# A change to a kernel

A Trainium2 kernel in Tile. Each change is traced through the code before it is run; then its result is given, and at the end why.

## The inputs

From the reference program:

~~~python
D_MODEL = 2048
BATCH = 1
SEQ = 256
DEPTH = 2
N_META = 16
N_A_LAYERS = DEPTH // 2
N_B_LAYERS = DEPTH - N_A_LAYERS
D_RNN = 5 * D_MODEL // 4
N_GATE_BLOCKS = 16
GATE_BLOCK = D_RNN // N_GATE_BLOCKS
CONV_WIDTH = 4
LRU_C = 8.0
HEAD_DIM = 128
N_DIFF_HEADS = D_MODEL // (2 * HEAD_DIM)
QK_WIDTH = 2 * N_DIFF_HEADS * HEAD_DIM
V_WIDTH = N_DIFF_HEADS * 2 * HEAD_DIM
D_FF = 4 * D_MODEL
ROPE_THETA = 10000.0
Q_BLOCK = 128
NORM_EPS = 1e-6
SUBLN_EPS = 1e-5
kernel_name = "yoco_rglru_diffattn_hybrid"
_drawn_inputs = setup_inputs
def setup_inputs(seed: int = 0) -> dict:
    key = jax.random.key(seed)
    ks = jax.random.split(key, 24)
    f32 = jnp.float32
    def nrm(k, shape, fan_in):
        return jax.random.normal(k, shape, f32) * (fan_in ** -0.5)
    def gain(k, shape):
        return 1.0 + 0.05 * jax.random.normal(k, shape, f32)
    u = jax.random.uniform(ks[10], (N_A_LAYERS, D_RNN), f32, minval=0.9, maxval=0.999)
    a0 = u ** (1.0 / LRU_C)
    a_lambda = jnp.log(a0) - jnp.log1p(-a0)
    return {
        "x": jax.random.normal(ks[0], (BATCH, SEQ, D_MODEL), f32),
        "meta_tokens": jax.random.normal(ks[1], (N_META, D_MODEL), f32),
        "a_norm_g": gain(ks[2], (N_A_LAYERS, D_MODEL)),
        "a_w_in": nrm(ks[3], (N_A_LAYERS, D_MODEL, 2 * D_RNN), D_MODEL),
        "a_conv_w": nrm(ks[4], (N_A_LAYERS, CONV_WIDTH, D_RNN), CONV_WIDTH),
        "a_conv_b": 0.02 * jax.random.normal(ks[5], (N_A_LAYERS, D_RNN), f32),
        "a_w_r": nrm(ks[6], (N_A_LAYERS, N_GATE_BLOCKS, GATE_BLOCK, GATE_BLOCK), GATE_BLOCK),
        "a_b_r": 0.02 * jax.random.normal(ks[7], (N_A_LAYERS, D_RNN), f32),
        "a_w_i": nrm(ks[8], (N_A_LAYERS, N_GATE_BLOCKS, GATE_BLOCK, GATE_BLOCK), GATE_BLOCK),
        "a_b_i": 0.02 * jax.random.normal(ks[9], (N_A_LAYERS, D_RNN), f32),
        "a_lambda": a_lambda,
        "a_w_out": nrm(ks[11], (N_A_LAYERS, D_RNN, D_MODEL), D_RNN),
        "kv_norm_g": gain(ks[12], (D_MODEL,)),
        "w_kv": nrm(ks[13], (D_MODEL, QK_WIDTH + V_WIDTH), D_MODEL),
        "b_norm_g": gain(ks[14], (N_B_LAYERS, D_MODEL)),
        "b_w_q": nrm(ks[15], (N_B_LAYERS, D_MODEL, QK_WIDTH), D_MODEL),
        "b_lambda": 0.1 * jax.random.normal(ks[16], (N_B_LAYERS, 4, HEAD_DIM), f32),
        "b_subln_g": gain(ks[17], (N_B_LAYERS, 2 * HEAD_DIM)),
        "b_w_o": nrm(ks[18], (N_B_LAYERS, V_WIDTH, D_MODEL), V_WIDTH),
        "mlp_norm_g": gain(ks[19], (DEPTH, D_MODEL)),
        "mlp_w1": nrm(ks[20], (DEPTH, D_MODEL, D_FF), D_MODEL),
        "mlp_w2": nrm(ks[21], (DEPTH, D_FF, D_MODEL), D_FF),
        "final_norm_g": gain(ks[22], (D_MODEL,)),
    }
def setup_inputs(seed=0):
    import zlib
    import numpy as np
    out = dict(_drawn_inputs(seed))
    spreads = {}
    factors = {'a_b_r': 8.0, 'a_b_i': 8.0, 'kv_norm_g': 2.716, 'b_norm_g': 6.325, 'b_subln_g': 3.041}
    for name, (base, spread) in spreads.items():
        noise = np.random.default_rng([zlib.crc32(name.encode()), seed]).standard_normal(out[name].shape)
        drawn = base * np.exp(spread * noise) if base else spread * noise
        out[name] = __import__('jax').numpy.asarray(drawn.astype(out[name].dtype))
    for name, factor in factors.items():
        out[name] = (out[name] * factor).astype(out[name].dtype)
    return out
~~~

## The kernel

This version passes the check below.

~~~python
import math
from contextlib import ExitStack
import numpy as np
import concourse.bass as bass
import concourse.tile as tile
from concourse import mybir
from concourse._compat import with_exitstack
from concourse.masks import make_identity
F32 = mybir.dt.float32
F32R = mybir.dt.float32r
AF = mybir.ActivationFunctionType
ALU = mybir.AluOpType
AX = mybir.AxisListType
PSUM = bass.MemoryType.PSUM
P = 128
D = 2048
SEQ = 256
NM = 16
T = NM + SEQ
KT = D // P
DR = 2560
RT = DR // P
FF = 8192
NH = 8
HD = 128
NG = 4
GW = NG * P
EPS = 1e-6
SUB_EPS = 1e-5
LAMBDA_INIT = 0.8 - 0.6 * math.exp(-0.3 * 1)
NEG = -1.0e30
FCH = 8
NF = FF // (FCH * P)
GELU_C = math.sqrt(2.0 / math.pi)
WBUFS = 3
AHEAD = 2
WARM = 10
GO = [0, 0, 1, 2, 3]
GN = [2, 3, 3, 3, 2]
GC = [0, 256, 640, 1024, 1408]
GWIDTH = 1664
@with_exitstack
def trunk(ctx: ExitStack, tc: tile.TileContext, a: dict, out: bass.AP):
    nc = tc.nc
    const = ctx.enter_context(tc.tile_pool(name="const", bufs=1))
    wp = ctx.enter_context(tc.tile_pool(name="wp", bufs=WBUFS))
    up = ctx.enter_context(tc.tile_pool(name="up", bufs=2 * KT))
    gps = ctx.enter_context(tc.tile_pool(name="gps", bufs=5, space=PSUM))
    mps = ctx.enter_context(tc.tile_pool(name="mps", bufs=3, space=PSUM))
    ctx.enter_context(tc.manual_schedule())
    def f32(ap):
        return ap.bitcast(F32)
    def act_tile(name):
        return up.tile([P, 2, T], F32R, tag="u", name=name)
    def acc_tile():
        return gps.tile([P, 512], F32, tag="acc", name="acc")
    def misc_tile():
        return mps.tile([P, 512], F32, tag="misc", name="misc")
    ones = const.tile([P, P], F32, name="ones")
    nc.gpsimd.memset(ones, 1.0)
    ident = const.tile([P, P], F32, name="ident")
    make_identity(nc, ident)
    eps = const.tile([P, 1], F32, name="eps")
    nc.gpsimd.memset(eps, EPS)
    sub_eps = const.tile([P, 1], F32, name="sub_eps")
    nc.gpsimd.memset(sub_eps, SUB_EPS)
    hT = const.tile([P, KT, T], F32, name="hT")
    rs = const.tile([P, T], F32, name="rs")
    ssum = const.tile([P, T], F32, name="ssum")
    cosr = const.tile([P, T], F32, name="cosr")
    sinr = const.tile([P, T], F32, name="sinr")
    sp = const.tile([P, 2, RT], F32, name="sp")
    par = [const.tile([P, P], F32, name=f"par{i}") for i in range(4)]
    stage = []
    where = {}
    rows = [0, 0, 0, 0]
    def param(s, name, src, n, queue=None):
        (queue or nc.gpsimd).dma_start(stage[s][rows[s] : rows[s] + n, :], src.rearrange("(r p) -> r p", p=P))
        where[name] = (s, rows[s])
        rows[s] += n
    def col(name, i=0):
        s, r = where[name]
        return par[s][:, r + i : r + i + 1]
    def cols(name, n, i=0):
        s, r = where[name]
        return par[s][:, r + i : r + i + n]
    def place_params(s):
        pt = misc_tile()
        nc.tensor.transpose(pt[:, : rows[s]], stage[s][: rows[s], :], ident[: rows[s], : rows[s]])
        nc.vector.tensor_copy(out=par[s][:, : rows[s]], in_=pt[:, : rows[s]])
    w_in, w_out, w_kv, w_q, w_o = a["a_w_in"][0], a["a_w_out"][0], a["w_kv"], a["b_w_q"][0], a["b_w_o"][0]
    w1s, w2s = [[a[name][i] for i in range(2)] for name in ("mlp_w1", "mlp_w2")]
    plan = []
    def plan_gemm(w, nk, k_base, n0):
        plan.extend((w, k_base + k0, n0) for k0 in range(0, nk, 4))
    def plan_mlp(layer):
        def first(f):
            for i in range(FCH // NG):
                plan_gemm(w1s[layer], KT, 0, f * FCH * P + i * GW)
        first(0)
        for f in range(NF):
            if f + 1 < NF:
                first(f + 1)
            for i in range(NG):
                plan_gemm(w2s[layer], FCH, f * FCH, i * GW)
    RNN_ORDER = (("x", 0), ("x", 1), ("g", 0), ("x", 2), ("g", 1), ("x", 3), ("g", 2), ("x", 4), ("g", 3), ("g", 4))
    for what, i in RNN_ORDER:
        plan_gemm(w_in, KT, 0, (DR if what == "x" else 0) + i * GW)
    for i in range(NG):
        plan_gemm(w_out, RT, 0, i * GW)
    plan_mlp(0)
    for i in range(NG):
        plan_gemm(w_q, KT, 0, i * GW)
    for i in range(NG):
        plan_gemm(w_kv, KT, 0, i * GW)
        plan_gemm(w_kv, KT, 0, D + i * GW)
    for i in range(NG):
        plan_gemm(w_o, KT, 0, i * GW)
    plan_mlp(1)
    loads, splits, used = [], [], [0]
    def load_next(parts=1):
        if len(loads) == len(plan):
            return
        w, k0, n0 = plan[len(loads)]
        wt = wp.tile([P, 4, GW], F32, tag="w", name="wt")
        for q in range(parts):
            lo, hi = q * 4 // parts, (q + 1) * 4 // parts
            nc.sync.dma_start(
                wt[:, lo:hi, :],
                w[(k0 + lo) * P : (k0 + hi) * P, n0 : n0 + GW].rearrange("(kt p) n -> p kt n", p=P),
            )
        loads.append(wt)
    def split_next():
        h = len(splits)
        if h == 2 * len(plan):
            return
        src = loads[h // 2][:, 2 * (h % 2) : 2 * (h % 2) + 2, :]
        wh = wp.tile([P, 2, GW], F32R, tag="wh", name="wh")
        wl = wp.tile([P, 2, GW], F32R, tag="wl", name="wl")
        nc.scalar.copy(out=wh, in_=src)
        nc.vector.tensor_tensor(out=wl, in0=src, in1=f32(wh), op=ALU.subtract)
        splits.append((wh, wl))
        if h % 2:
            load_next()
    def gemm(w, xs, n, k_base, n0, evac, side=()):
        accs = [acc_tile()[:, :n] for _ in range(NG)]
        nk = len(xs)
        for i in range(nk // 2):
            h = used[0]
            assert plan[h // 2][1:] == (k_base + 4 * (i // 2), n0) and plan[h // 2][0] is w
            while len(splits) < min(h + 1 + AHEAD, 2 * len(plan)):
                split_next()
            wh, wl = splits[h]
            used[0] += 1
            for j in range(NG):
                for kk in range(2):
                    k = 2 * i + kk
                    o = accs[j]
                    js = slice(j * P, (j + 1) * P)
                    x = xs[k]
                    nc.tensor.matmul(o, lhsT=wh[:, kk, js], rhs=x[:, 0, :n], start=k == 0, stop=False)
                    nc.tensor.matmul(o, lhsT=wh[:, kk, js], rhs=x[:, 1, :n], start=False, stop=False)
                    nc.tensor.matmul(o, lhsT=wl[:, kk, js], rhs=x[:, 0, :n], start=False, stop=k == nk - 1)
            if i < len(side):
                for f in side[i]:
                    f()
        evac(accs)
    def split_into(dsts, srcs, n):
        for dst, src in zip(dsts, srcs):
            nc.scalar.copy(out=dst[:, 0, :n], in_=src)
        for dst, src in zip(dsts, srcs):
            nc.vector.tensor_tensor(out=dst[:, 1, :n], in0=src, in1=f32(dst[:, 0, :n]), op=ALU.subtract)
    def scaled_inputs(ks, g, c0):
        n = T - c0
        us = [act_tile("u") for _ in ks]
        for u, k in zip(us, ks):
            nc.scalar.activation(out=u[:, 0, :n], in_=hT[:, k, c0:], func=AF.Copy, scale=col(g, k))
        for u, k in zip(us, ks):
            nc.vector.scalar_tensor_tensor(
                out=u[:, 1, :n], in0=hT[:, k, c0:], scalar=col(g, k), in1=f32(u[:, 0, :n]),
                op0=ALU.mult, op1=ALU.subtract,
            )
        return us
    def add_squares(pool, ks, c0):
        sqs = []
        for k in ks:
            sq = ssum if k == 0 else pool.tile([P, T], F32, tag="sq", name="sq", bufs=4)
            nc.scalar.activation(out=sq[:, c0:], in_=hT[:, k, c0:], func=AF.Square)
            sqs.append(sq)
        for k, sq in zip(ks, sqs):
            if k:
                nc.gpsimd.tensor_tensor(out=ssum[:, c0:], in0=ssum[:, c0:], in1=sq[:, c0:], op=ALU.add)
    def norm_scale(c0):
        pt = misc_tile()
        nc.tensor.matmul(pt[:, : T - c0], lhsT=ones, rhs=ssum[:, c0:], start=True, stop=True)
        nc.scalar.activation(out=rs[:, c0:], in_=pt[:, : T - c0], func=AF.Sqrt, scale=1.0 / D, bias=eps)
        nc.vector.reciprocal(out=rs[:, c0:], in_=rs[:, c0:])
    layer_a = ExitStack()
    gp = layer_a.enter_context(tc.tile_pool(name="gp", bufs=1))
    gstage = gp.tile([P, GWIDTH], F32, name="gstage")
    gh = gp.tile([P, GWIDTH], F32R, name="gh")
    gl = gp.tile([P, GWIDTH], F32R, name="gl")
    xps = [gp.tile([P, T + 3], F32, name=f"xp{i}") for i in range(4)]
    def load_gate(g, which):
        src = a[("a_w_r", "a_w_i")[which]][0]
        for b in range(4):
            lo = 160 * b
            while lo < 160 * (b + 1):
                i = lo // P
                hi = min(160 * (b + 1), (i + 1) * P)
                c = GC[i] + 160 * b - P * GO[i]
                nc.sync.dma_start(
                    gstage[lo - i * P : hi - i * P, c : c + 160], src[4 * g + b, lo - 160 * b : hi - 160 * b, :]
                )
                lo = hi
    with ExitStack() as ph:
        def row(name):
            return rp.tile([P, T], F32, tag="row", name=name, bufs=26)
        xr, xs, ge, gs, ys, gate, yt = {}, {}, {}, {}, {}, {}, []
        us = []
        inp = ExitStack()
        xin = inp.enter_context(tc.tile_pool(name="xin", bufs=4))
        tmp = inp.enter_context(tc.tile_pool(name="tmp0", bufs=1))
        stage += [tmp.tile([P, P], F32, name=f"stage{i}") for i in range(4)]
        sq = tmp.tile([P, 2, 4], F32, name="sq")
        nc.gpsimd.memset(gstage, 0.0)
        for xp in xps:
            nc.gpsimd.memset(xp[:, 0:3], 0.0)
        warm = misc_tile()
        for i in range(WARM):
            nc.tensor.matmul(warm[:, :P], lhsT=ones, rhs=ones, start=True, stop=True)
        param(3, "a_norm", a["a_norm_g"][0], KT, queue=nc.sync)
        xm = tmp.tile([NM, D], F32, name="xm")
        nc.sync.dma_start(xm, a["meta_tokens"])
        xts = []
        for c in range(KT // 4):
            cs = slice(c * GW, (c + 1) * GW)
            xt = xin.tile([P, 2, GW], F32, tag="xt", name="xt")
            nc.sync.dma_start(xt, a["x"][0][:, cs].rearrange("(t p) d -> p t d", p=P))
            xts.append(xt)
            if c == 0:
                load_next(parts=2)
        load_next()
        load_next()
        load_gate(0, 0)
        param(1, "conv_w", a["a_conv_w"][0].rearrange("j f -> (j f)"), 4 * RT)
        param(1, "conv_b", a["a_conv_b"][0], RT)
        param(1, "b_r", a["a_b_r"][0], RT)
        param(2, "b_i", a["a_b_i"][0], RT)
        param(2, "lam", a["a_lambda"][0], RT)
        param(0, "kv_norm", a["kv_norm_g"], KT)
        param(0, "b_norm", a["b_norm_g"][0], KT)
        param(0, "mlp0", a["mlp_norm_g"][0], KT)
        param(0, "mlp1", a["mlp_norm_g"][1], KT)
        param(0, "final", a["final_norm_g"], KT)
        param(0, "subln", a["b_subln_g"][0], 2)
        param(0, "b_lambda", a["b_lambda"][0].rearrange("i d -> (i d)"), 4)
        nc.gpsimd.dma_start(cosr, a["rope_cos"])
        nc.gpsimd.dma_start(sinr, a["rope_sin"])
        def turn_in(c):
            ks = range(4 * c, 4 * c + 4)
            pm = misc_tile()
            for j, k in enumerate(ks):
                nc.tensor.transpose(pm[:, j * P : j * P + NM], xm[:, k * P : (k + 1) * P], ident[:NM, :NM])
            nc.vector.tensor_copy(
                out=hT[:, 4 * c : 4 * c + 4, 0:NM], in_=pm.rearrange("p (j q) -> p j q", q=P)[:, :, :NM]
            )
            for t in range(2):
                pt = misc_tile()
                for j in range(4):
                    nc.tensor.transpose(pt[:, j * P : (j + 1) * P], xts[c][:, t, j * P : (j + 1) * P], ident)
                (nc.vector.tensor_copy, nc.scalar.copy)[t](
                    out=hT[:, 4 * c : 4 * c + 4, NM + t * P : NM + (t + 1) * P],
                    in_=pt.rearrange("p (j q) -> p j q", q=P),
                )
            us.extend(scaled_inputs(ks, "a_norm", 0))
        def token_squares(c):
            for t in range(2):
                junk = tmp.tile([P, GW], F32, tag="junk", name="junk", bufs=2)
                nc.scalar.activation(
                    out=junk, in_=xts[c][:, t, :], func=AF.Square, accum_out=sq[:, t, c : c + 1]
                )
        def first_scale():
            msq = tmp.tile([P, KT, NM], F32, name="msq")
            nc.scalar.activation(out=msq, in_=hT[:, :, 0:NM], func=AF.Square)
            ms = tmp.tile([P, NM], F32, name="ms")
            nc.vector.reduce_sum(out=ms, in_=msq.rearrange("p k t -> p t k"), axis=AX.X)
            one = tmp.tile([P, 2], F32, name="one")
            nc.vector.reduce_sum(out=one, in_=sq, axis=AX.X)
            pt = misc_tile()
            nc.tensor.matmul(pt[:, :NM], lhsT=ones, rhs=ms, start=True, stop=True)
            nc.scalar.activation(out=one, in_=one, func=AF.Sqrt, scale=1.0 / D, bias=eps)
            nc.scalar.activation(out=ms, in_=pt[:, :NM], func=AF.Sqrt, scale=1.0 / D, bias=eps)
            nc.vector.reciprocal(out=one, in_=one)
            nc.vector.reciprocal(out=rs[:, :NM], in_=ms)
            pt = misc_tile()
            for t in range(2):
                diag = tmp.tile([P, P], F32, name=f"diag{t}")
                nc.vector.tensor_scalar(
                    out=diag, in0=ident, scalar1=one[:, t : t + 1], scalar2=None, op0=ALU.mult
                )
                nc.tensor.matmul(pt[:, t * P : (t + 1) * P], lhsT=ones, rhs=diag, start=True, stop=True)
            nc.vector.tensor_copy(out=rs[:, NM:], in_=pt[:, :SEQ])
        def decay():
            lam = cols("lam", RT)
            lt = [rp.tile([P, RT], F32, name=f"lt{i}", bufs=1) for i in range(4)]
            nc.scalar.activation(out=lt[0], in_=lam, func=AF.Abs)
            nc.scalar.activation(out=lt[0], in_=lt[0], func=AF.Exp, scale=-1.0)
            nc.vector.tensor_scalar(out=lt[1], in0=lt[0], scalar1=2.0, scalar2=None, op0=ALU.add)
            nc.vector.reciprocal(out=lt[1], in_=lt[1])
            nc.vector.tensor_tensor(out=lt[1], in0=lt[0], in1=lt[1], op=ALU.mult)
            nc.vector.tensor_tensor(out=lt[2], in0=lt[1], in1=lt[1], op=ALU.mult)
            nc.vector.tensor_scalar(out=lt[3], in0=lt[2], scalar1=1.0 / 17, scalar2=None, op0=ALU.mult)
            for m in range(15, 1, -2):
                nc.vector.scalar_tensor_tensor(
                    out=lt[3], in0=lt[3], scalar=1.0 / m, in1=lt[2], op0=ALU.add, op1=ALU.mult
                )
            nc.vector.scalar_tensor_tensor(
                out=lt[3], in0=lt[3], scalar=1.0, in1=lt[1], op0=ALU.add, op1=ALU.mult
            )
            nc.vector.tensor_scalar(out=lt[0], in0=lam, scalar1=-1.0, scalar2=0.0, op0=ALU.mult, op1=ALU.max)
            nc.vector.scalar_tensor_tensor(
                out=lt[3], in0=lt[3], scalar=2.0, in1=lt[0], op0=ALU.mult, op1=ALU.add
            )
            nc.vector.tensor_scalar(out=sp[:, 0, :], in0=lt[3], scalar1=8.0, scalar2=None, op0=ALU.mult)
            nc.vector.tensor_scalar(out=sp[:, 1, :], in0=lt[3], scalar1=-8.0, scalar2=None, op0=ALU.mult)
        def evac_x(accs):
            for xp, acc in zip(xps, accs):
                nc.vector.tensor_tensor(out=xp[:, 3:], in0=acc, in1=rs, op=ALU.mult)
        def conv(base):
            for j in range(NG):
                t = base + j
                xr[t] = row("xr")
                nc.scalar.activation(
                    out=xr[t], in_=xps[j][:, 0:T], func=AF.Identity, scale=col("conv_w", t), bias=col("conv_b", t)
                )
            for j in range(NG):
                t = base + j
                for q in range(1, 4):
                    nc.vector.scalar_tensor_tensor(
                        out=xr[t], in0=xps[j][:, q : q + T], scalar=col("conv_w", q * RT + t), in1=xr[t],
                        op0=ALU.mult, op1=ALU.add,
                    )
        def split_x(ts):
            for t in ts:
                xs[t] = rp.tile([P, 2, T], F32R, tag="xs", name="xs", bufs=5)
            split_into([xs[t] for t in ts], [xr[t] for t in ts], T)
        def split_gate():
            nc.scalar.copy(out=gh, in_=gstage)
            nc.gpsimd.tensor_tensor(out=gl, in0=gstage, in1=f32(gh), op=ALU.subtract)
        def gates(g, which):
            bias = ("b_r", "b_i")[which]
            for j in range(5):
                pt = misc_tile()
                ins = [i for i in range(5) if GO[i] <= j < GO[i] + GN[i]]
                for i in ins:
                    c = GC[i] + (j - GO[i]) * P
                    x = xs[5 * g + i]
                    o = pt[:, :T]
                    nc.tensor.matmul(o, lhsT=gh[:, c : c + P], rhs=x[:, 0, :], start=i == ins[0], stop=False)
                    nc.tensor.matmul(o, lhsT=gh[:, c : c + P], rhs=x[:, 1, :], start=False, stop=False)
                    nc.tensor.matmul(o, lhsT=gl[:, c : c + P], rhs=x[:, 0, :], start=False, stop=i == ins[-1])
                s = row("gate")
                nc.scalar.activation(out=s, in_=pt[:, :T], func=AF.Sigmoid, bias=col(bias, 5 * g + j))
                gate[which, j] = s
        def gated_input(g):
            for j in range(5):
                nc.gpsimd.tensor_tensor(out=gate[1, j], in0=gate[1, j], in1=xr.pop(5 * g + j), op=ALU.mult)
        def powers(g, js):
            for j in js:
                t = 5 * g + j
                gate[2, j] = row("a")
                nc.scalar.activation(out=gate[2, j], in_=gate[0, j], func=AF.Exp, scale=sp[:, 1, t : t + 1])
                nc.scalar.activation(out=gate[0, j], in_=gate[0, j], func=AF.Tanh, scale=sp[:, 0, t : t + 1])
        def one_minus_square(js):
            a2 = {}
            for j in js:
                a2[j] = row("a2")
                nc.scalar.activation(out=a2[j], in_=gate[2, j], func=AF.Square)
            for j in js:
                nc.vector.scalar_tensor_tensor(
                    out=gate[0, j], in0=a2[j], scalar=1.0, in1=gate[0, j], op0=ALU.add, op1=ALU.mult
                )
        def roots():
            for j in range(5):
                nc.scalar.activation(out=gate[0, j], in_=gate[0, j], func=AF.Sqrt)
            for j in range(5):
                nc.gpsimd.tensor_tensor(out=gate[1, j], in0=gate[0, j], in1=gate[1, j], op=ALU.mult)
        def scan(g):
            for j in range(5):
                nc.vector.tensor_tensor_scan(
                    out=gate[0, j], data0=gate[2, j], data1=gate[1, j], initial=0.0, op0=ALU.mult, op1=ALU.add
                )
                ys[5 * g + j] = gate[0, j]
        def evac_g(base):
            def evac(accs):
                for j, acc in enumerate(accs):
                    ge[base + j] = row("ge")
                    nc.vector.tensor_tensor(out=ge[base + j], in0=acc, in1=rs, op=ALU.mult)
            return evac
        def gelu_in(base):
            for t in range(base, base + NG):
                gs[t] = row("gs")
                nc.scalar.activation(out=gs[t], in_=ge[t], func=AF.Square)
            for t in range(base, base + NG):
                nc.vector.tensor_scalar(
                    out=gs[t], in0=gs[t], scalar1=0.044715, scalar2=1.0, op0=ALU.mult, op1=ALU.add
                )
            for t in range(base, base + NG):
                nc.gpsimd.tensor_tensor(out=gs[t], in0=gs[t], in1=ge[t], op=ALU.mult)
        def gelu_out(base):
            for t in range(base, base + NG):
                nc.scalar.activation(out=gs[t], in_=gs[t], func=AF.Tanh, scale=GELU_C)
            for t in range(base, base + NG):
                nc.vector.scalar_tensor_tensor(
                    out=ge[t], in0=gs.pop(t), scalar=1.0, in1=ge[t], op0=ALU.add, op1=ALU.mult
                )
        def finish(upto):
            ts = range(len(yt), upto)
            for t in ts:
                nc.vector.scalar_tensor_tensor(
                    out=ge[t], in0=ys.pop(t), scalar=0.5, in1=ge[t], op0=ALU.mult, op1=ALU.mult
                )
            new = [act_tile("y") for _ in ts]
            split_into(new, [ge.pop(t) for t in ts], T)
            yt.extend(new)
        def do(f, *args):
            return lambda: f(*args)
        def gemm_x(i, side):
            gemm(w_in, us, T, 0, DR + i * GW, evac_x, side)
        def gemm_g(i, side):
            gemm(w_in, us, T, 0, i * GW, evac_g(NG * i), side)
        place_params(3)
        turn_in(0)
        us.extend([None] * 12)
        del us[4:]
        class Lazy(list):
            def __len__(self):
                return KT
        us = Lazy(us)
        gemm_x(0, [
            [do(turn_in, 1)], [], [do(turn_in, 2), do(token_squares, 0)], [do(token_squares, 1)],
            [do(turn_in, 3)], [do(token_squares, 2), do(place_params, 1)],
            [do(token_squares, 3), do(place_params, 2), do(place_params, 0)], [do(first_scale)],
        ])
        inp.close()
        rp = ph.enter_context(tc.tile_pool(name="rp", bufs=2))
        gemm_x(1, [
            [do(conv, 0)], [], [do(decay)], [], [do(split_x, range(0, 4))], [do(split_gate)],
            [do(load_gate, 0, 1)],
        ])
        for g in range(4):
            lo, hi = 5 * g, 5 * g + 5
            have = NG * (g + 1)
            last = g == 3
            if g:
                early = [do(split_x, range(lo, have))]
            else:
                early = []
            gemm_g(g, [
                [do(conv, have)], early, [], [do(split_x, range(have, hi))], [do(gates, g, 0)],
                [do(split_gate)], [] if last else [do(load_gate, g + 1, 0)], [do(gates, g, 1)],
            ])
            (gemm_g if last else gemm_x)(g + 1 if last else g + 2, [
                [do(gated_input, g), do(gelu_in, NG * g)], [do(gelu_out, NG * g)],
                [do(powers, g, range(0, 3))], [do(powers, g, range(3, 5)), do(one_minus_square, range(0, 3))],
                [do(one_minus_square, range(3, 5)), do(roots)], [] if last else [do(split_gate)],
                [do(scan, g)] + ([] if last else [do(load_gate, g + 1, 1)]),
                [do(finish, NG * (g + 1))],
            ])
        us = Lazy()
        def evac_h(base):
            def evac(accs):
                ks = range(base, base + NG)
                for k, acc in zip(ks, accs):
                    nc.vector.tensor_tensor(out=hT[:, k, :], in0=hT[:, k, :], in1=acc, op=ALU.add)
                us.extend(scaled_inputs(ks, "mlp0", 0))
                add_squares(rp, ks, 0)
            return evac
        yl = yt
        class LazyY:
            def __len__(self):
                return RT
            def __getitem__(self, i):
                return yl[i]
        for i in range(NG):
            gemm(w_out, LazyY(), T, 0, i * GW, evac_h(NG * i), [
                [do(gelu_in, 16)], [do(gelu_out, 16)], [do(finish, RT)],
            ] if i == 0 else ())
    layer_a.close()
    def mlp(layer, c0, us, evac_last):
        n = T - c0
        w1, w2 = w1s[layer], w2s[layer]
        with tc.tile_pool(name=f"mp{layer}", bufs=NG) as mp:
            def first(f):
                hid = []
                def evac(accs):
                    zs = [mp.tile([P, T], F32, tag="z", name="z")[:, :n] for _ in accs]
                    qs = [mp.tile([P, T], F32, tag="q", name="q")[:, :n] for _ in accs]
                    for z, acc in zip(zs, accs):
                        nc.vector.tensor_tensor(out=z, in0=acc, in1=rs[:, c0:], op=ALU.mult)
                    for z, q in zip(zs, qs):
                        nc.vector.scalar_tensor_tensor(out=q, in0=z, scalar=0.0, in1=z, op0=ALU.max, op1=ALU.mult)
                    hs = [act_tile("hid") for _ in accs]
                    split_into(hs, qs, n)
                    hid.extend(hs)
                for i in range(FCH // NG):
                    side = [[], [], [], [lambda: norm_scale(c0)]] if f == 0 and i == 0 else ()
                    gemm(w1, us, n, 0, f * FCH * P + i * GW, evac, side)
                return hid
            def second(f, hid):
                for i in range(NG):
                    def evac(accs):
                        ks = range(NG * i, NG * (i + 1))
                        for k, acc in zip(ks, accs):
                            h = hT[:, k, c0:]
                            nc.vector.tensor_tensor(out=h, in0=h, in1=acc, op=ALU.add)
                        if f == NF - 1:
                            evac_last(mp, ks)
                    gemm(w2, hid, n, f * FCH, i * GW, evac)
            pending = first(0)
            for f in range(NF):
                hid = pending
                if f + 1 < NF:
                    pending = first(f + 1)
                second(f, hid)
    uq = []
    def after_mlp0(mp, ks):
        uq.extend(scaled_inputs(ks, "b_norm", 0))
        add_squares(mp, ks, 0)
    mlp(0, 0, us, after_mlp0)
    with ExitStack() as ph:
        ap_ = ph.enter_context(tc.tile_pool(name="ap", bufs=2))
        identr = ap_.tile([P, P], F32R, name="identr", bufs=1)
        mask = ap_.tile([P, 2, 2, P], F32R, name="mask", bufs=1)
        msrc = ap_.tile([P, 2, P], F32, name="msrc", bufs=1)
        lp = ap_.tile([P, 2], F32, name="lp", bufs=1)
        nlam = ap_.tile([P, 1], F32, name="nlam", bufs=1)
        sg = ap_.tile([P, 2], F32, name="sg", bufs=1)
        def prepare():
            nc.gpsimd.memset(msrc, 0.0)
            nc.gpsimd.affine_select(
                out=msrc[:, 1, :], in_=msrc[:, 1, :], pattern=[[-1, P]], compare_op=ALU.is_ge, fill=NEG,
                base=0, channel_multiplier=1,
            )
            nc.vector.tensor_copy(out=identr, in_=ident)
            for b in range(2):
                nc.vector.tensor_copy(out=mask[:, 0, b, :], in_=msrc[:, 1, :])
                nc.vector.tensor_copy(out=mask[:, 1, b, :], in_=msrc[:, b, :])
            lv = cols("b_lambda", 4).rearrange("p (i j) -> p i j", j=2)
            nc.vector.tensor_tensor(out=lp, in0=lv[:, :, 0], in1=lv[:, :, 1], op=ALU.mult)
            pt = misc_tile()
            nc.tensor.matmul(pt[:, :2], lhsT=ones, rhs=lp, start=True, stop=True)
            nc.scalar.activation(out=lp, in_=pt[:, :2], func=AF.Exp)
            nc.vector.scalar_tensor_tensor(
                out=nlam, in0=lp[:, 1:2], scalar=-LAMBDA_INIT, in1=lp[:, 0:1], op0=ALU.add, op1=ALU.subtract
            )
            nc.vector.tensor_scalar(
                out=sg, in0=cols("subln", 2), scalar1=1.0 - LAMBDA_INIT, scalar2=None, op0=ALU.mult
            )
        def scale_rope():
            norm_scale(0)
            nc.vector.tensor_tensor(out=cosr, in0=cosr, in1=rs, op=ALU.mult)
            nc.vector.tensor_tensor(out=sinr, in0=sinr, in1=rs, op=ALU.mult)
        def rope(dsts, accs, c0):
            n = T - c0
            t1s = [ap_.tile([P, T], F32, tag="rt", name="rt", bufs=4)[:, :n] for _ in accs]
            for dst, acc, t1 in zip(dsts, accs, t1s):
                nc.vector.tensor_tensor(out=t1[0:64], in0=acc[64:128], in1=sinr[64:128, c0:], op=ALU.mult)
                nc.vector.tensor_tensor(out=t1[64:128], in0=acc[0:64], in1=sinr[0:64, c0:], op=ALU.mult)
                nc.vector.tensor_tensor(out=dst, in0=acc, in1=cosr[:, c0:], op=ALU.mult)
            for dst, t1 in zip(dsts, t1s):
                nc.gpsimd.tensor_tensor(out=dst, in0=dst, in1=t1, op=ALU.add)
        qt, uk = {}, Lazy()
        for i in range(NG):
            def evac_q(accs):
                qs = [ap_.tile([P, SEQ], F32, tag="q", name="q", bufs=KT) for _ in accs]
                rope(qs, accs, NM)
                for j, q in enumerate(qs):
                    qt[NG * i + j] = q
            def more_uk(i=i):
                uk.extend(scaled_inputs(range(NG * i, NG * (i + 1)), "kv_norm", 0))
            side = [[], [], [more_uk], [scale_rope] if i == 0 else [], [], [prepare] if i == 1 else []]
            gemm(w_q, [u[:, :, NM:] for u in uq], SEQ, 0, i * GW, evac_q, side)
        def scores(h, kt, b, st):
            e = NM + (b + 1) * P
            scale = 1.0 / math.sqrt(HD)
            sm = ap_.tile([P, 4], F32, tag="sm", name="sm", bufs=4)
            if b == 0:
                both = misc_tile()[:, : 2 * e].rearrange("p (c q) -> p c q", c=2)
                ps = [both[:, 0, :], both[:, 1, :]]
            else:
                ps = [misc_tile()[:, :e] for c in range(2)]
            for c in range(2):
                nc.tensor.matmul(
                    ps[c], lhsT=qt[2 * h + c][:, b * P : (b + 1) * P], rhs=kt[2 * h + c][:, :e],
                    start=b == 1 or c == 0, stop=False,
                )
                if b == 1:
                    nc.tensor.matmul(ps[c][:, NM:], lhsT=identr, rhs=mask[:, 1], start=False, stop=True)
            if b == 0:
                nc.tensor.matmul(both[:, :, NM:], lhsT=identr, rhs=mask[:, 0], start=False, stop=True)
                nc.vector.reduce_max(out=sm[:, 0:2], in_=both, axis=AX.X)
            else:
                for c in range(2):
                    nc.vector.reduce_max(out=sm[:, c : c + 1], in_=ps[c], axis=AX.X)
            nc.vector.tensor_scalar(out=sm[:, 0:2], in0=sm[:, 0:2], scalar1=-scale, scalar2=None, op0=ALU.mult)
            pr = []
            for c in range(2):
                p = ap_.tile([P, T], F32, tag="p", name="p", bufs=6)
                nc.scalar.activation(
                    out=p[:, :e], in_=ps[c], func=AF.Exp, scale=scale, bias=sm[:, c : c + 1],
                    accum_out=sm[:, 2 + c : 3 + c],
                )
                pr.append(p)
            st[h, b] = pr, sm
        def blend(h, b, st):
            e = NM + (b + 1) * P
            pr, sm = st[h, b]
            nc.vector.reciprocal(out=sm[:, 2:4], in_=sm[:, 2:4])
            nc.vector.tensor_tensor(out=sm[:, 3:4], in0=sm[:, 3:4], in1=nlam, op=ALU.mult)
            nc.scalar.activation(out=pr[0][:, :e], in_=pr[0][:, :e], func=AF.Copy, scale=sm[:, 2:3])
            nc.vector.scalar_tensor_tensor(
                out=pr[0][:, :e], in0=pr[1][:, :e], scalar=sm[:, 3:4], in1=pr[0][:, :e],
                op0=ALU.mult, op1=ALU.add,
            )
        def turn(h, b, st, at):
            if b == 0:
                at[h] = (
                    ap_.tile([NM, SEQ], F32, tag="atm", name="atm"),
                    ap_.tile([P, SEQ], F32, tag="at0", name="at0"),
                    ap_.tile([P, P], F32, tag="at1", name="at1"),
                )
            p = st[h, b][0][0]
            bs = slice(b * P, (b + 1) * P)
            tp = misc_tile()
            nc.tensor.transpose(tp[:NM, 0:P], p[:, 0:NM], ident)
            nc.tensor.transpose(tp[:, P : 2 * P], p[:, NM : NM + P], ident)
            if b:
                nc.tensor.transpose(tp[:, 2 * P : 3 * P], p[:, NM + P : T], ident)
            nc.scalar.copy(out=at[h][0][:, bs], in_=tp[:NM, 0:P])
            nc.scalar.copy(out=at[h][1][:, bs], in_=tp[:, P : 2 * P])
            if b:
                nc.scalar.copy(out=at[h][2], in_=tp[:, 2 * P : 3 * P])
        def place_v(j, vt, vs3):
            tp = misc_tile()
            nc.tensor.transpose(tp[:NM, 0:P], vt[j][:, 0:NM], ident)
            nc.tensor.transpose(tp[:, P : 2 * P], vt[j][:, NM : NM + P], ident)
            nc.tensor.transpose(tp[:, 2 * P : 3 * P], vt[j][:, NM + P : T], ident)
            js = slice(j * P, (j + 1) * P)
            nc.scalar.copy(out=vs3[0][:, js], in_=tp[:NM, 0:P])
            nc.scalar.copy(out=vs3[1][:, js], in_=tp[:, P : 2 * P])
            nc.scalar.copy(out=vs3[2][:, js], in_=tp[:, 2 * P : 3 * P])
        def weigh(h, at, vs3, st):
            vm, v0, v1 = vs3
            atm, at0, at1 = at[h]
            po = misc_tile().rearrange("p (v q) -> p v q", v=2)
            for v in range(2):
                c = 2 * (h % 2) + v
                vs = slice(c * P, (c + 1) * P)
                nc.tensor.matmul(po[:, v, :], lhsT=vm[:, vs], rhs=atm, start=v == 0, stop=False)
                nc.tensor.matmul(po[:, v, :], lhsT=v0[:, vs], rhs=at0, start=False, stop=False)
                nc.tensor.matmul(po[:, v, P:], lhsT=v1[:, vs], rhs=at1, start=False, stop=v == 1)
            sq = ap_.tile([P, 2, SEQ], F32, tag="osq", name="osq")
            nc.scalar.activation(out=sq, in_=po, func=AF.Square)
            nc.vector.tensor_tensor(out=sq[:, 0, :], in0=sq[:, 0, :], in1=sq[:, 1, :], op=ALU.add)
            st[h] = po, sq
        def sub_norm(h, st):
            po, sq = st[h]
            ss = misc_tile()
            nc.tensor.matmul(ss[:, :SEQ], lhsT=ones, rhs=sq[:, 0, :], start=True, stop=True)
            ro = ap_.tile([P, SEQ], F32, tag="ro", name="ro")
            nc.scalar.activation(out=ro, in_=ss[:, :SEQ], func=AF.Sqrt, scale=1.0 / (2 * HD), bias=sub_eps)
            nc.vector.reciprocal(out=ro, in_=ro)
            ofs = []
            for v in range(2):
                of = ap_.tile([P, SEQ], F32, tag="of", name="of")
                nc.vector.scalar_tensor_tensor(
                    out=of, in0=po[:, v, :], scalar=sg[:, v : v + 1], in1=ro, op0=ALU.mult, op1=ALU.mult
                )
                ofs.append(of)
            os_ = [act_tile("o") for v in range(2)]
            split_into(os_, ofs, SEQ)
            ot.extend(os_)
        ot = Lazy()
        after_v = ()
        for pair in range(NH // 2):
            kt, vt, st, at = {}, {}, {}, {}
            def evac_k(accs):
                ks = [ap_.tile([P, T], F32, tag="k", name="k", bufs=6) for _ in accs]
                rope(ks, accs, 0)
                for j, k in enumerate(ks):
                    kt[NG * pair + j] = k
            def evac_v(accs):
                for j, acc in enumerate(accs):
                    vt[j] = ap_.tile([P, T], F32, tag="vt", name="vt", bufs=4)
                    nc.vector.tensor_tensor(out=vt[j], in0=acc, in1=rs, op=ALU.mult)
            gemm(w_kv, uk, T, 0, pair * GW, evac_k, after_v)
            h0, h1 = 2 * pair, 2 * pair + 1
            gemm(w_kv, uk, T, 0, D + pair * GW, evac_v, [
                [], [do(scores, h0, kt, 0, st)], [do(blend, h0, 0, st), do(scores, h0, kt, 1, st)],
                [do(turn, h0, 0, st, at), do(blend, h0, 1, st), do(scores, h1, kt, 0, st)],
                [do(turn, h0, 1, st, at), do(blend, h1, 0, st), do(scores, h1, kt, 1, st)],
                [do(turn, h1, 0, st, at), do(blend, h1, 1, st)], [do(turn, h1, 1, st, at)],
            ])
            vs3 = (
                ap_.tile([NM, GW], F32, tag="vm", name="vm", bufs=1),
                ap_.tile([P, GW], F32, tag="v0", name="v0", bufs=1),
                ap_.tile([P, GW], F32, tag="v1", name="v1", bufs=1),
            )
            after_v = [
                [do(place_v, 0, vt, vs3), do(place_v, 1, vt, vs3)], [do(place_v, 2, vt, vs3), do(place_v, 3, vt, vs3)],
                [do(weigh, h0, at, vs3, st)], [do(weigh, h1, at, vs3, st), do(sub_norm, h0, st)],
                [do(sub_norm, h1, st)],
            ]
        us = Lazy()
        for i in range(NG):
            def evac_o(accs):
                ks = range(NG * i, NG * (i + 1))
                for k, acc in zip(ks, accs):
                    h = hT[:, k, NM:]
                    nc.vector.tensor_tensor(out=h, in0=h, in1=acc, op=ALU.add)
                us.extend(scaled_inputs(ks, "mlp1", NM))
                add_squares(ap_, ks, NM)
            gemm(w_o, ot, SEQ, 0, i * GW, evac_o, after_v if i == 0 else ())
    with tc.tile_pool(name="fp", bufs=1) as fp:
        osb = fp.tile([P, 2, D], F32, name="osb")
        def after_mlp1(mp, ks):
            fs = []
            for k in ks:
                f = mp.tile([P, T], F32, tag="z", name="f")
                nc.scalar.activation(out=f[:, :SEQ], in_=hT[:, k, NM:], func=AF.Copy, scale=col("final", k))
                fs.append(f)
            add_squares(mp, ks, NM)
            for k, f in zip(ks, fs):
                tp = misc_tile()
                for t in range(2):
                    nc.tensor.transpose(tp[:, t * P : (t + 1) * P], f[:, t * P : (t + 1) * P], ident)
                nc.vector.tensor_copy(
                    out=osb[:, :, k * P : (k + 1) * P], in_=tp[:, : 2 * P].rearrange("p (t q) -> p t q", t=2)
                )
        mlp(1, NM, us, after_mlp1)
        rt = fp.tile([P, 2], F32, name="rt")
        pt = misc_tile()
        for t in range(2):
            nc.tensor.matmul(
                pt[:, 2 * t : 2 * t + 2], lhsT=ssum[:, NM + t * P : NM + (t + 1) * P], rhs=ones[:, 0:2],
                start=True, stop=True,
            )
        nc.scalar.activation(
            out=rt, in_=pt[:, 0:4].rearrange("p (t i) -> p t i", i=2)[:, :, 0], func=AF.Sqrt,
            scale=1.0 / D, bias=eps,
        )
        nc.vector.reciprocal(out=rt, in_=rt)
        for c in range(2):
            for t in range(2):
                cs = slice(c * D // 2, (c + 1) * D // 2)
                if t == 0:
                    nc.vector.tensor_scalar_mul(osb[:, t, cs], osb[:, t, cs], rt[:, t : t + 1])
                else:
                    nc.scalar.activation(out=osb[:, t, cs], in_=osb[:, t, cs], func=AF.Copy, scale=rt[:, t : t + 1])
                nc.sync.dma_start(out[0][t * P : (t + 1) * P, cs], osb[:, t, cs])
def _rope_tables():
    freq = np.arange(0, HD, 2, dtype=np.float32) / np.float32(HD)
    inv = (np.float32(1.0) / (np.float32(10000.0) ** freq)).astype(np.float32)
    ang = inv[:, None] * np.arange(T, dtype=np.float32)[None, :]
    cos, sin = np.cos(ang).astype(np.float32), np.sin(ang).astype(np.float32)
    return np.concatenate([cos, cos]), np.concatenate([sin, -sin])
_INS = [
    "x", "meta_tokens", "a_norm_g", "a_w_in", "a_conv_w", "a_conv_b", "a_w_r", "a_b_r", "a_w_i", "a_b_i",
    "a_lambda", "a_w_out", "kv_norm_g", "w_kv", "b_norm_g", "b_w_q", "b_lambda", "b_subln_g", "b_w_o",
    "mlp_norm_g", "mlp_w1", "mlp_w2", "final_norm_g",
]
def kernel(**inputs):
    import concourse.bacc as bacc
    from concourse.bass_utils import run_bass_kernel_spmd
    nc = bacc.Bacc("TRN2", target_bir_lowering=False, num_devices=1)
    given = {name: np.ascontiguousarray(inputs[name]) for name in _INS}
    given["rope_cos"], given["rope_sin"] = _rope_tables()
    arrays, args = {}, {}
    for name, v in given.items():
        arrays[f"in_{name}"] = v
        args[name] = nc.dram_tensor(f"in_{name}", v.shape, mybir.dt.from_np(v.dtype), kind="ExternalInput").ap()
    out = nc.dram_tensor("out_0", (1, SEQ, D), F32, kind="ExternalOutput").ap()
    with tile.TileContext(nc) as tc:
        trunk(tc, args, out)
    r = run_bass_kernel_spmd(nc, [arrays], core_ids=[0])
    return r.results[0]["out_0"]
~~~

## The check

Each version is built for the chip and then run in the instruction-level simulator with its race detector on. The run must end, and the outputs must be finite and agree with the reference within bounds. A version can fail by a data race, a semaphore race, a deadlock, NaN or inf, wrong values, a read of memory that it has not written, or a refusal by the build. The simulator fills memory that was never written with NaN and refuses most reads of bytes that still belong to an earlier tile. Tile gives a tile its slot at its first write; tiles of one tag take their slots in the order in which the code first writes them, while other ready work may be reordered; a deadlock over slots is found when the kernel is built. The race detector takes semaphore waits and drains, with what follows from them, as order. Queue order serves between TensorE's matmuls and transposes, except in the row-tile case below; on another engine it does not order a compute instruction's write after an earlier compute instruction's read, whatever the distance. It also counts as data races, when nothing orders them, two engines on one PSUM bank and 32-partition quadrant, reads included; two matmuls from different row tiles of one tiling mode into one bank and quadrant; and two Pool instructions in which different Q7 cores both read or both write the same 16 partitions, the cores being counted from each operand's start partition. A wait on an engine's compute instruction covers its earlier compute instructions. Most reads of SBUF or PSUM bytes last written under another tensor's name are refused, padding included.

## Change 1, to the kernel above

~~~diff
--- before.py
+++ after.py
@@ -161,10 +161,11 @@
                     nc.tensor.matmul(o, lhsT=wh[:, kk, js], rhs=x[:, 0, :n], start=k == 0, stop=False)
                     nc.tensor.matmul(o, lhsT=wh[:, kk, js], rhs=x[:, 1, :n], start=False, stop=False)
                     nc.tensor.matmul(o, lhsT=wl[:, kk, js], rhs=x[:, 0, :n], start=False, stop=k == nk - 1)
+            if i == nk // 2 - 1:
+                evac(accs)
             if i < len(side):
                 for f in side[i]:
                     f()
-        evac(accs)
     def split_into(dsts, srcs, n):
         for dst, src in zip(dsts, srcs):
             nc.scalar.copy(out=dst[:, 0, :n], in_=src)
@@ -327,14 +328,14 @@
         def evac_x(accs):
             for xp, acc in zip(xps, accs):
                 nc.vector.tensor_tensor(out=xp[:, 3:], in0=acc, in1=rs, op=ALU.mult)
-        def conv(base):
-            for j in range(NG):
+        def conv(base, js):
+            for j in js:
                 t = base + j
                 xr[t] = row("xr")
                 nc.scalar.activation(
                     out=xr[t], in_=xps[j][:, 0:T], func=AF.Identity, scale=col("conv_w", t), bias=col("conv_b", t)
                 )
-            for j in range(NG):
+            for j in js:
                 t = base + j
                 for q in range(1, 4):
                     nc.vector.scalar_tensor_tensor(
@@ -445,28 +446,26 @@
         ])
         inp.close()
         rp = ph.enter_context(tc.tile_pool(name="rp", bufs=2))
+        A, B = range(0, 2), range(2, 4)
         gemm_x(1, [
-            [do(conv, 0)], [], [do(decay)], [], [do(split_x, range(0, 4))], [do(split_gate)],
+            [do(conv, 0, A)], [do(conv, 0, B)], [do(decay)], [do(split_gate)], [do(split_x, range(0, 4))],
             [do(load_gate, 0, 1)],
         ])
         for g in range(4):
             lo, hi = 5 * g, 5 * g + 5
             have = NG * (g + 1)
             last = g == 3
-            if g:
-                early = [do(split_x, range(lo, have))]
-            else:
-                early = []
             gemm_g(g, [
-                [do(conv, have)], early, [], [do(split_x, range(have, hi))], [do(gates, g, 0)],
-                [do(split_gate)], [] if last else [do(load_gate, g + 1, 0)], [do(gates, g, 1)],
+                [do(conv, have, A)], [do(conv, have, B)], [do(split_x, range(lo, have))] if g else [],
+                [do(split_x, range(have, hi))], [do(gates, g, 0)] + ([do(finish, have - 6)] if g else []),
+                [do(split_gate)] + ([do(finish, have - 4)] if g else []),
+                [] if last else [do(load_gate, g + 1, 0)], [do(gates, g, 1)],
             ])
             (gemm_g if last else gemm_x)(g + 1 if last else g + 2, [
                 [do(gated_input, g), do(gelu_in, NG * g)], [do(gelu_out, NG * g)],
                 [do(powers, g, range(0, 3))], [do(powers, g, range(3, 5)), do(one_minus_square, range(0, 3))],
                 [do(one_minus_square, range(3, 5)), do(roots)], [] if last else [do(split_gate)],
                 [do(scan, g)] + ([] if last else [do(load_gate, g + 1, 1)]),
-                [do(finish, NG * (g + 1))],
             ])
         us = Lazy()
         def evac_h(base):
@@ -485,7 +484,7 @@
                 return yl[i]
         for i in range(NG):
             gemm(w_out, LazyY(), T, 0, i * GW, evac_h(NG * i), [
-                [do(gelu_in, 16)], [do(gelu_out, 16)], [do(finish, RT)],
+                [do(gelu_in, 16), do(finish, 14)], [do(gelu_out, 16), do(finish, 16)], [do(finish, 18)], [do(finish, RT)],
             ] if i == 0 else ())
     layer_a.close()
     def mlp(layer, c0, us, evac_last):
~~~

### Trace

1. The diff, hunk by hunk.
- Hunk 1, `gemm`: `evac(accs)` moves from after the loop into trip `i == nk // 2 - 1`, ahead of `side[i]`. It touches every gemm whose side list has an entry at the last trip, the `acc` PSUM tag, and whatever each evac reads (`rs`, `cosr`, `sinr`).
- Hunk 2, `conv`: takes `js`, so each call handles two of the four `xps` tiles; tag `row`, dict `xr`.
- Hunk 3, RNN schedule: `conv` is split into A and B; `split_gate`, `split_x` and `load_gate` move in `gemm_x(1)`; `finish` leaves the last side slot of the second gemm and moves into the next `gemm_g` with `have - 6` and `have - 4`. Tags `row` (26 slots), `xs` (5), `u` (32).
- Hunk 4, first `w_out` gemm: `finish` in four pieces, 14, 16, 18, 20; list `yt`.

2. Which gemms have a side entry at the last trip? With `nk = KT = 16` the trips are i = 0..7 and evac is now traced at i = 7, before `side[7]`.
- `gemm_x(0)`: the side list has eight entries, and index 7 is `[do(first_scale)]`.
- `gemm_x(1)`: six entries, so none at 7.
- `gemm_g(g)`: eight entries, and index 7 is `[do(gates, g, 1)]`.
- Second gemm of each g: now seven entries.
- `w_out`: nk = 20, last trip 9, four entries.
- MLP `first`: four entries. `second`: nk = 8, no side.
- `w_q`: six entries. `w_kv`: five and seven entries. `w_o`: five entries.

Only `gemm_x(0)` and `gemm_g(g)` swap the order of evac and a side function.

3. `gemm_x(0)`, trip 7. The evac is `evac_x`:
`nc.vector.tensor_tensor(out=xp[:, 3:], in0=acc, in1=rs, op=ALU.mult)`, four times, for `xps[0..3]`. It reads all 272 columns of `rs` on 128 partitions.

Who writes `rs` before this point? It is declared as `rs = const.tile([P, T], F32, name="rs")`, with no memset and no DMA into it. The writers are:
- `first_scale`: `nc.vector.reciprocal(out=rs[:, :NM], in_=ms)` and `nc.vector.tensor_copy(out=rs[:, NM:], in_=pt[:, :SEQ])`;
- `norm_scale`: the Sqrt activation and the reciprocal, first called in `mlp(0, ...)`, much later.

`first_scale` is called only from `side[7]` of this gemm. The old order at the end was trip 7 matmuls, `first_scale`, `evac_x`. The new order is trip 7 matmuls, `evac_x`, `first_scale`.

4. Can the schedule still put the write first? Dependencies come from the order in which accesses are traced. The four reads of `rs` are now traced before any write of it, so they carry no read-after-write edge. The two writes in `first_scale` come after those reads and are ordered behind them as writes after reads. The reads therefore meet `rs` unwritten on every schedule. The arguments agree: `gemm_x` passes `evac_x` directly, and `len(us)` is 16 through `Lazy.__len__`, so `nk // 2 - 1 = 7` is the same trip as `side[7]`.

5. How it shows. A tile gets its slot at its first write, and here the first access to `rs` is a read. At run time the bytes either were never written or belong to no write under the name `rs`; this is a read of memory the kernel has not written. If the read were let through with the NaN fill, `xp[:, 3:]` becomes NaN for channel tiles 0..3, then `xr[0..3]`, `xs[0..3]`, the gates of group 0, `yt`, and through `w_out` all of `hT`. How the builder treats a tile read before its first write is not among the printed lines. The printed lines establish the unwritten read itself.

6. `gemm_g(g)`, trip 7: `evac_g` now precedes `gates(g, 1)`. The evac reads `acc` and `rs`, by then written, and writes new `row("ge")` tiles. `gates` reads `gh`, `gl`, `xs` and writes `misc` and `row("gate")`. The two share no data, only the order of first writes under tag `row`, which step 9 counts.

7. `conv` halves and the gate staging. `conv(0, A)` and `conv(0, B)` sit at trips 0 and 1 of `gemm_x(1)` and read `xps` before that gemm's evac at trip 7 rewrites them. `split_x(range(0, 4))` at trip 4 finds `xr[0..3]`. In `gemm_g(0)`, `have = 4`: A gives `xr[4], xr[5]`, B gives `xr[6], xr[7]`, and `split_x(range(4, 5))` at trip 3 follows. For g = 1, `split_x(range(5, 8))` at trip 2 and `range(8, 10)` at trip 3 give five `xs` tiles, after `gates(0, 1)` ended the reads of the earlier five. For g = 3, `range(15, 16)` and `range(16, 20)` are again five. `split_gate` at trip 3 reads `gstage` from `load_gate(0, 0)`, and `load_gate(0, 1)` at trip 5 is traced after it, so Tile orders the overwrite.

8. `finish` indices. For g = 1, `have = 8`: `finish(2)` handles t = 0, 1 and `finish(4)` t = 2, 3. `ys[0..4]` come from `scan(0)` and `ge[0..3]` from `gelu_out(0)`, both in the preceding gemm. For g = 3: `finish(10)`, `finish(12)` use `ge[8..11]` from `gelu_out(8)` and `ys[8..11]` from scans 1 and 2. In `w_out`, trip i reads `yl[2i], yl[2i+1]`; `yt` holds 12 tiles at entry, 14 after trip 0, 16, 18, and 20 after trip 3, ahead of trips 6 to 9 that need them. `finish(18)` at trip 2 follows `gelu_out(16)` at trip 1. Tag `u`: up to `gemm_g(4)` there are 16 `us` plus 12 `y` tiles, 28 of 32, and the old `us` are dead before the rest arrive.

9. Does tag `row` exceed 26 slots now that `finish` is later? In `gemm_g(3)` at trip 4: `xr[15..19]` 5, `ys[8..14]` 7, `ge[8..11]` 4, new gates 5, total 21. The two `finish` calls free 8, leaving 13. The evac adds 4 and `gates(3, 1)` adds 5, total 22. In `gemm_g(4)`, `gated_input` frees 5 and `gelu_in` adds 4, 21; `gelu_out` frees 4, 17; `powers` adds 5 and `a2` up to 5, of which the first three die at trip 3, so the peak is 25. For g = 1 at trip 4: `xr[5..11]` 7, `ys` 5, `ge` 4, gates 5, 21; after `finish` 13; then 22 at trip 7, the same pattern. Live tiles stay within 26, so no cycle over slots follows from the count.

10. Weighing. Steps 6 to 9 close on the trace order and the counts. The fault of steps 3 to 5 is certain on every schedule and lies in the first gemm, before any other changed code runs: `evac_x` reads `rs` before `first_scale` writes it. The forecast is a failure as a read of memory never written, with NaN downstream or a refusal at build as the less likely forms of report.

Verdict before the run: it reads memory that it has not written, or goes out of bounds (chance of passing: 2 in 100).

### Result

The version read memory that it had not written, or went out of bounds.

~~~text
RuntimeError: Attempt to read data for sbuf tensor rs_84 (id: 11) accessed memory that's uninitialized
~~~

## Trying a fix

Steps 3 to 5 found this fault. The tensor `rs_84` is the tile `rs`. The four `evac_x` multiplies of `gemm_x(0)`, now traced at trip 7 ahead of `side[7]`, read it before `first_scale`, its first writer, whatever the schedule.

~~~diff
--- before.py
+++ after.py
@@ -443,5 +443,5 @@
             [do(turn_in, 1)], [], [do(turn_in, 2), do(token_squares, 0)], [do(token_squares, 1)],
             [do(turn_in, 3)], [do(token_squares, 2), do(place_params, 1)],
-            [do(token_squares, 3), do(place_params, 2), do(place_params, 0)], [do(first_scale)],
+            [do(token_squares, 3), do(place_params, 2), do(place_params, 0), do(first_scale)],
         ])
         inp.close()
~~~

At the end of slot 6 `first_scale` still follows `turn_in(3)` and all four `token_squares`, so `hT` and `sq` are complete, and it precedes the evac of trip 7. Its two `misc` tiles are short-lived among three slots. Later `rs` writers already precede their evacs. Counts for `row` peak at 25 of 26, `xs` at 5 and `u` within 32. A fault hidden behind the first remains the small risk. Chance of passing: 93 in 100.

The patched version passed the check.

The run confirms that slot 6 puts the writes of `rs` before its readers, and that the rest of change 1 passes with it; the patched version was not run on a chip. The patch cures the fault. It puts the matmuls of `first_scale` ahead of trip 7's on TensorE; in change 1 they stood behind them. Keeping the evac after the loop for this one gemm is another place to mend.

## Why change 1 failed

The rule comes from the code and the message: dependencies follow traced order, so a read traced before any write of the bytes that it reads, as here, carries no read-after-write edge, and most such reads of SBUF are refused. In the original kernel `evac(accs)` stood after the loop, behind every side entry.

A chip would be harmed too (not run): by the code, `xps[0..3]` would be scaled by leftover SBUF bytes instead of the norm scale, and the error reaches the output through `w_out`.

The trace in hindsight. The forecast was right, and steps 3 and 4 decided it. One detail of step 1 is false: `split_x` does not move in `gemm_x(1)`, where it stays at trip 4 while `split_gate` goes from trip 5 to 3 and `load_gate` from 6 to 5; the `split_x` that moves is `split_x(range(lo, have))` in `gemm_g`, from trip 1 to 2. This does not touch the fault. Step 5 left open how the builder treats a read before the first write; the result is a refused read, and the NaN path it sketched was not run. The trace named no second fault. The schedule of steps 6 to 9 stands unchanged in the patched version, whose pass agrees with the recounted numbers, a peak of 25 of 26 `row` tiles, and 28 of 32 `u` tiles up to `gemm_g(4)`, rising to all 32 at the third `w_out` evacuation (20 `y` tiles plus 12 new inputs), in the simulator.

To carry over. When an evacuation is moved ahead of a loop's side work, list every side entry that it now precedes, in every caller, and check whether that entry writes what the evacuation reads, be it a first write or a new value, or reads what the evacuation overwrites.
